# A change to a kernel

A Trainium2 kernel in raw Bass. Each change is traced through the code before it is run; then its result is given, and at the end why.

## The inputs

From the reference program:

~~~python
D_MODEL = 2048
BATCH = 1
SEQ = 256
DEPTH = 1
DEC_BATCH = 8
DEC_SEQ = 1
PAST_LEN = 2048
PAGE_SIZE = 128
D_MIX = D_MODEL
D_S5 = D_MIX // 2
D_M2 = D_MIX - D_S5
S5_CH = 16
S5_GROUPS = D_S5 // S5_CH
S5_N = 64
M2_HEADDIM = 64
M2_HEADS = D_M2 // M2_HEADDIM
M2_NGROUPS = 2
M2_DSTATE = 128
M2_CONV = 4
M2_CHUNK = 128
M2_CONV_DIM = D_M2 + 2 * M2_NGROUPS * M2_DSTATE
D_IN_PROJ = D_S5 + D_M2 + M2_CONV_DIM + M2_HEADS
MEM_LEN = 256
XA_HEADS = 4
XA_HEADDIM = D_MODEL // XA_HEADS
MOE_GROUPS = 4
MOE_PER_GROUP = 8
MOE_EXPERTS = MOE_GROUPS * MOE_PER_GROUP
MOE_TOPK = 2
MOE_FF = D_MODEL // 8
RMS_EPS = 1e-6
kernel_name = 'hymba_s5_ssd_hmoe_decode_step'
~~~

The reference program's inputs, by name, type and shape:

~~~text
x_prompt: float32 [1, 256, 2048]
x_sample: float32 [8, 1, 2048]
mem_prompt: float32 [1, 256, 2048]
state_s5_re: float32 [1, 8, 64, 64]
state_s5_im: float32 [1, 8, 64, 64]
state_ssm: float32 [1, 8, 16, 64, 128]
state_conv: float32 [1, 8, 3, 1536]
cache_mem_k: float32 [1, 8, 256, 4, 512]
cache_mem_v: float32 [1, 8, 256, 4, 512]
norm_mix_w: float32 [1, 2048]
w_in: float32 [1, 2048, 3600]
s5_a_re: float32 [1, 64, 64]
s5_a_im: float32 [1, 64, 64]
s5_log_dt: float32 [1, 64]
s5_b_re: float32 [1, 64, 64, 16]
s5_b_im: float32 [1, 64, 64, 16]
s5_c_re: float32 [1, 64, 16, 64]
s5_c_im: float32 [1, 64, 16, 64]
s5_d: float32 [1, 1024]
s5_glu_w: float32 [1, 1024, 1024]
s5_glu_b: float32 [1, 1024]
s5_norm_w: float32 [1, 1024]
m2_conv_w: float32 [1, 4, 1536]
m2_conv_b: float32 [1, 1536]
m2_dt_bias: float32 [1, 16]
m2_a_log: float32 [1, 16]
m2_d: float32 [1, 16]
m2_norm_w: float32 [1, 1024]
w_out: float32 [1, 2048, 2048]
norm_xa_w: float32 [1, 2048]
norm_mem_w: float32 [1, 2048]
xa_wq: float32 [1, 2048, 2048]
xa_wk: float32 [1, 2048, 2048]
xa_wv: float32 [1, 2048, 2048]
xa_wo: float32 [1, 2048, 2048]
norm_ffn_w: float32 [1, 2048]
router_coarse_w: float32 [1, 2048, 4]
router_coarse_b: float32 [1, 4]
router_fine_w: float32 [1, 2048, 32]
router_fine_b: float32 [1, 32]
moe_w_gate: float32 [1, 32, 2048, 256]
moe_w_up: float32 [1, 32, 2048, 256]
moe_w_down: float32 [1, 32, 256, 2048]
norm_final_w: float32 [2048]
~~~

## The kernel

This version passes the check below. Parts that the changes do not touch are left out, as marked.

~~~python
from contextlib import ExitStack
import math
import concourse.bass as bass
from concourse import mybir
F32, I32, BF16 = mybir.dt.float32, mybir.dt.int32, mybir.dt.bfloat16
ALU = mybir.AluOpType
ACT = mybir.ActivationFunctionType
AX = mybir.AxisListType
P = 128
D = 2048
KB = D // P
TP, TS = 256, 8
# ... lines 13 to 50 left out
    def __init__(self, sem, n=0):
        self.sem, self.base, self.n = sem, n, n
# ... lines 53 to 61 left out
    def at(self, count):
        return self.base + count
# ... lines 64 to 67 left out
def build(nc, I, O):
    Signal.every, Signal.spare = [], []
    ctx = ExitStack()
    with ctx, nc.allow_non_contiguous_dma(reason="small parameters, loaded once"):
# ... lines 72 to 82 left out
        S, H = SH[:, 0:6144], SH[:, 6144:6144 + 28 * T]
# ... lines 84 to 93 left out
        ps = ctx.enter_context(nc.psum_tensor("ps", [P, 8, 512], F32))
# ... lines 95 to 192 left out
        def put_unit(sp, pair, j):
            e = pair * 2 + j % 2
            if j < 4:
                half = j // 2
                for w, name in enumerate(("moe_w_gate", "moe_w_up")):
# ... lines 198 to 328 left out
        with nc.Block() as block:
            @block.sync
            def _(sp):
# ... lines 332 to 344 left out
                for i, name in enumerate(("state_s5_re", "state_s5_im")):
                    load(h0rows[:, i], I[name][0].rearrange("(a b) (t g) n -> (b t) a (g n)", a=2, g=2), s5_in)
                for i, name in enumerate(("s5_b_re", "s5_b_im")):
                    load(braw[:, i], I[name][0].rearrange("(t a) n c -> (a n) t c", a=2), s5_in)
                load_through(sp, 3)
                for i, name in enumerate(("s5_c_re", "s5_c_im")):
# ... lines 351 to 420 left out
            def _(pe):
# ... lines 422 to 448 left out
                def s5_rows():
# ... lines 450 to 455 left out
                    for i, r in enumerate((r_mag, r_turn, r_cor, r_coi, r_ar, r_ai, r_nai)):
# ... lines 457 to 543 left out
            def _(dve):
# ... lines 545 to 603 left out
                for i, (c1, c2, op) in enumerate(((COR, COI, ALU.subtract), (COI, COR, ALU.add))):
# ... lines 605 to 798 left out
        def s5_sync(sp):
# ... lines 800 to 803 left out
            for i, (name, sname) in enumerate((("p_s5_re", "s_s5_re"), ("p_s5_im", "s_s5_im"))):
# ... lines 805 to 1086 left out
  fout.rearrange("p (k n) -> p k n", n=P)).then_inc(fin_stored.sem, fin_stored.up(16))
# ... lines 1088 to 1258 left out
            def _(dve):
# ... lines 1260 to 1266 left out
                for i, src in enumerate((dtk, da)):
# ... lines 1268 to 1377 left out
                for i, (root, x, y, w, done) in enumerate(((root_m2, z, z, m2_wc, m2_normed), (root_s5, sig, u, s5_wc, s5_normed))):
# ... lines 1379 to 1481 left out
        (q_done, q_taken, qt_done, part_ready, rest_ready, qrow_done, qrow_taken, sscore, small_taken, sst_done,
# ... lines 1483 to 1497 left out
        with nc.Block() as block:
# ... lines 1499 to 1543 left out
            def _(pe):
# ... lines 1545 to 1635 left out
                def sums():
                    pe.wait_ge(squares.sem, squares.at(1))
                    parts = (sqA[:, 0, :], last_square)
                    for a in range(2):
                        for i, x in enumerate(parts):
                            nc.tensor.matmul(ps[:, 7, a:a + 1], x[:, a * P:(a + 1) * P], ones[:, 0:1],
                                             start=(i == 0), stop=(i == 1))
                    for i, x in enumerate(parts):
# ... lines 1644 to 1703 left out
            def _(dve):
                st = stepper(dve, "dve")
                v = nc.vector
                def query_rest(h):
# ... lines 1708 to 1712 left out
                    dve.sem_inc(rest_ready.sem, rest_ready.up())
                    n = 96
                    dve.wait_ge(part_ready.sem, part_ready.at(3 * h + 2))
                    v.tensor_tensor(q_rest[n:P, :], q_rest[n:P, :], q_parts[n:P, h % 2, :], ALU.subtract).then_inc(
                        rest_ready.sem, rest_ready.up())
# ... lines 1718 to 1786 left out
            def _(act):
# ... lines 1788 to 1794 left out
                def query_split(h):
# ... lines 1796 to 1799 left out
                    act.wait_ge(rest_ready.sem, rest_ready.at(2 * h + 1))
                    nc.scalar.copy(q_parts[64:P, h % 2, :], q_rest[64:P, :]).then_inc(part_ready.sem, part_ready.up())
                    act.wait_ge(rest_ready.sem, rest_ready.at(2 * h + 2))
# ... lines 1803 to 1865 left out
        Signal.retire((q_done, q_taken, qt_done, part_ready, rest_ready, qrow_done, qrow_taken, sscore, small_taken,
# ... lines 1867 to 1903 left out
        (rw_in, fine_in, wo_done, weighted, xtok_done, part_ready, rest_ready, second_ready, third_ready,
# ... lines 1905 to 1938 left out
        y_sums = work[:, 4204:4216].rearrange("p (a k) -> p a k", a=3)
        y_root = work[:, 4216:4219]
        y_warm = work[:, 4220:4221]
        ROW_BLOCKS = ((0, 0), (0, 1), (1, 0), (1, 1), (0, 2), (2, 0), (2, 1), (1, 2), (2, 2), (3, 2), (3, 0), (3, 1))
        ROW_BANKS = (2, 3, 4, 5, 6, 7, 0, 1)
        OUT_PIECES = ((0, 0), (1, 0), (2, 0), (0, 1), (1, 1), (2, 1))
        (w_row_in, x_final, y_done, y_squared, y_weighted, y_rooted, y_scale, scaled_v, scaled_s, scaled_p,
         out_stored) = (signal(f"final_{n}") for n in (
             "weight_row_loaded", "x_block_ready", "rows_transposed", "rows_squared", "rows_weighted", "root_ready",
             "scale_ready", "second_rows_scaled", "first_rows_scaled", "sample_rows_scaled", "outputs_stored"))
        with nc.Block() as block:
            @block.sync
            def _(sp):
                first, n = G["xa_wo"]
                sp.dma_start(rw[:, :, 0:4], by_rows(I["router_coarse_w"][0])).then_inc(rw_in.sem, rw_in.up(16))
                sp.dma_start(rw[:, :, 4:36], by_rows(I["router_fine_w"][0])).then_inc(fine_in.sem, fine_in.up(16))
                load_through(sp, first + n)
                for j in (4, 5):
                    put_unit(sp, 0, j)
                for j in range(4):
                    sp.wait_ge(*used(first + n - NS + j))
                    put_unit(sp, 0, j)
                with sp.Fori(0, PAIRS - 1) as it:
                    for j in range(UNITS):
                        sp.wait_ge(unit_used.sem, unit_used.at(j + 1 + it * UNITS))
                        put_unit(sp, it + 1, j)
                sp.wait_ge(unit_used.sem, unit_used.at((PAIRS - 1) * UNITS + 1))
                sp.dma_start(w_row, I["norm_final_w"].rearrange("(o n) -> o n", o=1).to_broadcast([P, D])).then_inc(
                    w_row_in.sem, w_row_in.up(16))
                for n, (a, half) in enumerate(OUT_PIECES):
                    cols2 = slice(1024 * half, 1024 * half + 1024)
                    done = scaled_v if a == 1 else scaled_s if a == 0 else scaled_p
                    sp.wait_ge(done.sem, done.at(half + 1))
                    if a < 2:
                        sp.dma_start(O["y_prompt"][0][a * P:(a + 1) * P, cols2], yrows[:, a, cols2]).then_inc(
                            out_stored.sem, out_stored.up(16))
                    else:
                        sp.dma_start(O["y_sample"].rearrange("b s n -> (b s) n")[:, cols2],
                                     yrows[0:TS, 2, cols2]).then_inc(out_stored.sem, out_stored.up(16))
                sp.wait_ge(out_stored.sem, out_stored.at(96))
            @block.gpsimd
            def _(pool):
                st = stepper(pool, "pool")
                gp = nc.gpsimd
                st(gp.iota(places_i, pattern=[[1, CAP]], base=0, channel_multiplier=0))
                st(gp.tensor_copy(places, places_i))
                gp.tensor_copy(eye_b, ident[:, :]).then_inc(eye_ready.sem, eye_ready.up())
                gp.tensor_copy(ones_b, ones[:, :]).then_inc(eye_ready.sem, eye_ready.up())
                gp.tensor_copy(tri_b, tri[:, :]).then_inc(eye_ready.sem, eye_ready.up())
                st(gp.memset(pick_s, 0.0))
                for e in range(2):
                    gp.tensor_copy(pick_s[:, 64 * e + CAP:64 * e + SLOTS], ident[0:TS, 0:TS]).then_inc(
                        eye_ready.sem, eye_ready.up())
                for k in range(1, KB - 1):
                    pool.wait_ge(squares.sem, squares.at(k + 1))
                    if k > 1:
                        pool.wait_ge(squares_added.sem, squares_added.at(k - 1))
                    gp.tensor_tensor(sq[:, 0, :], sq[:, 0, :], sq[:, k, :], ALU.add).then_inc(
                        squares_added.sem, squares_added.up())
                pool.wait_ge(rows_done.sem, rows_done.at(1))
                gp.memset(picked[:, :, :, :, CAP:WIDE], 0.0).then_inc(picks_zeroed.sem, picks_zeroed.up())
                for n in (6, 7):
                    pool.wait_ge(second_ready.sem, second_ready.at(n + 1))
                    gp.tensor_tensor(tok_block(x_parts[2], n), x_rest[:, n % 2], tok_block(x_parts[1], n),
                                     ALU.subtract).then_inc(third_ready.sem, third_ready.up())
                pool.wait_ge(chosen_ready.sem, chosen_ready.at(1))
                pool.wait_ge(st_taken.sem, st_taken.at(1))
                gp.memset(xg[:, :, :, :, SLOTS:WIDE].rearrange("p b k e t -> p (b k e) t"), 0.0).then_inc(
                    sample_slots.sem, sample_slots.up())
                for b in range(3):
                    for e in range(2):
                        gp.tensor_copy(xg[:, b, :, e, CAP:SLOTS], xsT).then_inc(sample_slots.sem, sample_slots.up())
                pool.wait_ge(y_scale.sem, y_scale.at(2))
                pool.wait_ge(y_weighted.sem, y_weighted.at(12))
                for half in range(2):
                    y = yrows[0:TS, 2, 1024 * half:1024 * half + 1024]
                    gp.tensor_scalar(y, y, y_root[0:TS, 2:3], None, ALU.mult).then_inc(scaled_p.sem, scaled_p.up())
            @block.tensor
            def _(pe):
                first = G["xa_wo"][0]
                def logits(k):
                    if k == 0:
                        pe.wait_ge(rw_in.sem, rw_in.n)
                        pe.wait_ge(fine_in.sem, fine_in.n)
                    pe.wait_ge(weighted.sem, weighted.at(k + 1))
                    mm = nc.tensor.matmul(ps[0:36, 4, 0:T], rw[:, k, :], xw[:, k, :], start=(k == 0),
                                          stop=(k == KB - 1))
                    if k == KB - 1:
                        mm.then_inc(rows_done.sem, rows_done.up())
                def tokens_by_row(n):
                    a, k4 = n % 2, n // 2
                    if n >= 2:
                        pe.wait_ge(rest_ready.sem, rest_ready.at(n - 1))
                    pe.wait_ge(weighted.sem, weighted.at(4 * k4 + 4))
                    for k in range(4 * k4, 4 * k4 + 4):
                        mm = nc.tensor.transpose(ps[:, 5 + n % 2, (k % 4) * P:(k % 4 + 1) * P],
                                                 xw[:, k, a * P:(a + 1) * P], ident[:, :])
                    mm.then_inc(xtok_done.sem, xtok_done.up())
                def samples_by_row(k4):
                    if k4:
                        pe.wait_ge(strow_taken.sem, strow_taken.at(k4))
                    for k in range(4 * k4, 4 * k4 + 4):
                        mm = nc.tensor.transpose(ps[0:TS, 7, (k % 4) * P:(k % 4 + 1) * P], xw[:, k, TP:T], ident[:, :])
                    mm.then_inc(strow_done.sem, strow_done.up())
                for k in range(KB):
                    g, o = first + k // 2, k % 2
                    if o == 0:
                        pe.wait_ge(*loaded(g))
                    if k >= 4:
                        pe.wait_ge(block_taken.sem, block_taken.at(8 + k - 3))
                    w = slot(g).rearrange("p (k n) -> p k n", n=256)
                    for d in range(KB):
                        mm = nc.tensor.matmul(ps[:, k % 4, 0:T], w[:, d, o * P:(o + 1) * P], xn[:, d, :],
                                              start=(d == 0), stop=(d == KB - 1))
                    which = wo_done if o == 0 else slab_used
                    mm.then_inc(which.sem, which.up())
                    if k == 4:
                        pe.wait_ge(eye_ready.sem, eye_ready.at(5))
                        nc.tensor.matmul(ps[:, 7, 504:504 + TS], pick_s, pick_s[:, CAP:SLOTS], start=True,
                                         stop=True).then_inc(ss_done.sem, ss_done.up())
                    if k >= 2:
                        logits(k - 2)
                    if k >= 5 and (k - 5) % 4 < 2:
                        tokens_by_row(2 * ((k - 5) // 4) + (k - 5) % 4)
# ... lines 2063 to 2071 left out
                for a in range(3):
                    n = P if a < 2 else TS
                    for i, x in enumerate(parts):
# ... lines 2075 to 2100 left out
                with pe.If(crowd > CAP):
# ... lines 2102 to 2106 left out
                    mm.then_inc(gt_done.sem, 1)
                    pe.wait_ge(gt_taken.sem, gt_taken.at(1))
                    pe.wait_ge(second_ready.sem, second_ready.at(8))
                    pe.wait_ge(third_ready.sem, third_ready.at(8))
                    pe.wait_ge(st_taken.sem, st_taken.at(1))
                    for a in range(3):
                        n = P if a < 2 else TS
                        mm = nc.tensor.matmul(ps[:, 3, a * P:a * P + n], root[0:n, a:a + 1].to_broadcast([n, P]),
                                              ident[0:n, 0:n], start=True, stop=True)
                    mm.then_inc(xn_done.sem, 1)
                    for k in range(KB):
                        if k >= 4:
                            pe.wait_ge(xn_taken.sem, xn_taken.at(k - 2))
                        for a in range(2):
                            for part in range(3):
                                mm = nc.tensor.matmul(ps[:, 4 + k % 4, a * P:(a + 1) * P],
                                                      x_parts[part][:, a, k * P:(k + 1) * P], eye_b,
                                                      start=(part == 0), stop=(part == 2))
                        mm.then_inc(xn_done.sem, 1)
                    pe.wait_ge(xn_taken.sem, xn_taken.at(KB + 2))
                    for e in range(EXPERTS):
                        if e >= 4:
                            pe.wait_ge(gb_taken.sem, gb_taken.at(e - 3))
                        nc.tensor.matmul(ps[:, 4 + e % 4, 0:T], ident[0:32, e:e + 1].to_broadcast([32, P]),
                                         gT, start=True, stop=True).then_inc(gb_done.sem, gb_done.up())
                    pe.wait_ge(gb_taken.sem, gb_taken.at(EXPERTS))
                    with pe.Fori(0, PAIRS) as it:
                        for e in range(2):
                            pe.wait_ge(unit_loaded[e].sem, it * 32 + 32)
                            pe.wait_ge(unit_loaded[2 + e].sem, it * 32 + 32)
                            for which in range(2):
                                if which == 0:
                                    pe.wait_ge(silu_ready.sem, silu_ready.at(2 * e + 2 + it * 4))
                                else:
                                    pe.wait_ge(mid_ready.sem, mid_ready.at(e + 1 + it * 2))
                                for f in range(2):
                                    for k in range(KB):
                                        w = gate_up_unit(e, k // 8)[:, which, k % 8, f * P:(f + 1) * P]
                                        mm = nc.tensor.matmul(ps[:, 2 * which + f, 0:T], w, xn[:, k, :],
                                                              start=(k == 0), stop=(k == KB - 1))
                                    mm.then_inc(half_done.sem, 1)
                        pe.wait_ge(half_done.sem, half_done.at(8 + it * 8))
                        pe.sem_inc(unit_used.sem, 4)
                        pe.wait_ge(unit_loaded[4].sem, it * 16 + 16)
                        pe.wait_ge(unit_loaded[5].sem, it * 16 + 16)
                        pe.wait_ge(mid_ready.sem, mid_ready.at(3 + it * 2))
                        for d in range(KB):
                            pe.wait_ge(down_taken.sem, down_taken.at(d + 1 + it * 16))
                            for j in range(4):
                                mm = nc.tensor.matmul(ps[:, 4 + d % 4, 0:T],
                                                      down_unit(j // 2)[:, j % 2, d * P:(d + 1) * P],
                                                      mid_d[:, j, :], start=(j == 0), stop=(j == 3))
                            mm.then_inc(down_done.sem, 1)
                        pe.wait_ge(down_done.sem, down_done.at(16 + it * 16))
                        pe.sem_inc(unit_used.sem, 2)
                def last_bank(d):
                    return (6, 7, 0, 1)[d % 4]
                def gather(q, half):
# ... lines 2165 to 2175 stand in the diff
                            for part in range(3):
                                for a in range(2):
                                    mm = nc.tensor.matmul(
                                        ps[:, 6 + f % 2, (k % 2) * 4 * CAP:(k % 2 + 1) * 4 * CAP],
                                        x_parts[part][:, a, k * P:(k + 1) * P],
                                        picked[:, q % 2, a, :, 0:CAP],
                                        start=(part == 0 and a == 0), stop=(part == 2 and a == 1))
                        mm.then_inc(fill_done.sem, 1)
                def gate_up(p):
                    pe.wait_ge(fill_taken.sem, fill_taken.at(16 * (p // 2 + 1)))
                    if p:
                        pe.wait_ge(g_mid_ready.sem, g_mid_ready.at(p))
                    else:
                        pe.wait_ge(sample_slots.sem, sample_slots.at(7))
                    for half in range(2):
                        for e in range(2):
                            pe.wait_ge(unit_loaded[2 * half + e].sem, 32 * (p + 1))
                        for k in range(8 * half, 8 * half + 8):
                            for e in range(2):
                                mm = nc.tensor.matmul(ps[64 * e:64 * e + 64, 0, :], xg[:, p % 3, k, e, :],
                                                      gate_up_unit(e, half)[:, :, k % 8, :],
                                                      start=(k == 0), stop=(k == KB - 1), tile_position=(0, 64 * e))
                                if k % 8 == 7:
                                    mm.then_inc(unit_used.sem, 1)
                def scatter(p):
                    last = p == PAIRS - 1
                    if not last:
                        pe.wait_ge(outs_taken.sem, outs_taken.at(4 * p + 4))
                    for d in range(KB):
                        if last and d % 4 == 0:
                            pe.wait_ge(outs_taken.sem, outs_taken.at(4 * p + d // 4 + 1))
                        if d >= 4:
                            if last:
                                pe.wait_ge(x_final.sem, x_final.at(d - 3))
                            else:
                                pe.wait_ge(scatter_taken.sem, scatter_taken.at(16 * p + d - 3))
                        for i in range(3):
                            mm = nc.tensor.matmul(ps[:, last_bank(d) if last else 2 + d % 4, 0:T],
                                                  out_parts[i][:, d * P:(d + 1) * P],
                                                  slot_of[:, p % 2, :], start=(i == 0), stop=(i == 2))
                        mm.then_inc(scatter_done.sem, 1)
                def slots(p):
                    pe.wait_ge(picked_ready.sem, picked_ready.at(p // 2 + 1))
                    if p == 0:
                        pe.wait_ge(scl_ready.sem, scl_ready.at(1))
                    else:
                        pe.wait_ge(midt_taken.sem, midt_taken.at(p))
                    e = 2 * (p % 2)
                    own = [picked[:, p // 2 % 2, a, e:e + 2, :].rearrange("p e t -> p (e t)") for a in range(2)]
                    for a in range(2):
                        nc.tensor.matmul(ps[:, 1, a * P:(a + 1) * P], own[a], eye_b, start=True, stop=True)
                    for a in range(3):
                        n = P if a < 2 else TS
                        mm = nc.tensor.matmul(ps[:, 1, TP:TP + 12], own[a] if a < 2 else pick_s,
                                              scl[0:n, a, 2 * p:2 * p + 2, :].rearrange("p e c -> p (e c)"),
                                              start=(a == 0), stop=(a == 2))
                    mm.then_inc(slots_done.sem, 1)
                def middle(p):
                    pe.wait_ge(g_mid_ready.sem, g_mid_ready.at(p + 1))
                    for f in range(2):
                        mm = nc.tensor.transpose(ps[:, 1, f * P:(f + 1) * P], g_mid[:, f * P:(f + 1) * P], ident[:, :])
                    mm.then_inc(midt_done.sem, 1)
                def down(p):
                    pe.wait_ge(unit_loaded[4].sem, 16 * (p + 1))
                    pe.wait_ge(unit_loaded[5].sem, 16 * (p + 1))
                    pe.wait_ge(midt_taken.sem, midt_taken.at(p + 1))
                    for n in range(4):
                        if p:
                            pe.wait_ge(scatter_taken.sem, scatter_taken.at(16 * p - 3 + n))
                        for f in range(2):
                            for e in range(2):
                                mm = nc.tensor.matmul(ps[64 * e:64 * e + 64, 2 + n, :],
                                                      g_midT[:, f * P + 64 * e:f * P + 64 * e + 64],
                                                      down_unit(e)[:, f, 512 * n:512 * n + 512],
                                                      start=(f == 0), stop=(f == 1), tile_position=(0, 64 * e))
                                if n == 3 and f == 1:
                                    mm.then_inc(unit_used.sem, 1)
                        if n < 3:
                            mm.then_inc(outs_done.sem, 1)
                with pe.Else():
                    gather(0, 0)
                    gather(0, 1)
                    slots(0)
                    for p in range(PAIRS):
                        gate_up(p)
                        if p:
                            scatter(p - 1)
                        middle(p)
                        if p // 2 < QUADS - 1:
                            gather(p // 2 + 1, p % 2)
                        if p + 1 < PAIRS:
                            slots(p + 1)
                        down(p)
                    scatter(PAIRS - 1)
                for n, (k4, a) in enumerate(ROW_BLOCKS):
                    rows = P if a < 2 else TS
                    pe.wait_ge(x_final.sem, x_final.at(4 * k4 + 4 if n < 4 else KB))
                    if n >= 8:
                        pe.wait_ge(y_weighted.sem, y_weighted.at(n - 7))
                    for k in range(4 * k4, 4 * k4 + 4):
                        mm = nc.tensor.transpose(ps[0:rows, ROW_BANKS[n % 8], (k % 4) * P:(k % 4 + 1) * P],
                                                 XT[:, k, a * P:a * P + rows], ident[:, :])
                    mm.then_inc(y_done.sem, y_done.up())
            @block.scalar
            def _(act):
                def first_part(n):
                    act.wait_ge(xtok_done.sem, xtok_done.at(n + 1))
                    nc.scalar.copy(tok_block(x_parts[0], n), tok_bank(5 + n % 2)).then_inc(
                        part_ready.sem, part_ready.up())
                def second_part(n):
                    act.wait_ge(rest_ready.sem, rest_ready.at(n + 1))
                    nc.scalar.copy(tok_block(x_parts[1], n), x_rest[:, n % 2]).then_inc(
                        second_ready.sem, second_ready.up())
                def sample_rows(k4):
                    act.wait_ge(strow_done.sem, strow_done.at(k4 + 1))
                    nc.scalar.copy(xs_tok[:, :, 32 * k4:32 * k4 + 32], tok_bank(7, TS)).then_inc(
                        strow_taken.sem, strow_taken.up())
                for k in range(KB):
                    act.wait_ge(block_taken.sem, block_taken.at(8 + k + 1))
                    nc.scalar.activation(xw[:, k, :], XT[:, k, :], ACT.Copy, scale=w_ffn[:, k:k + 1]).then_inc(
                        weighted.sem, weighted.up())
                    nc.scalar.activation(sq[:, k, :] if k < KB - 1 else last_square, XT[:, k, :], ACT.Square).then_inc(
                        squares.sem, squares.up())
                    if k == KB - 1:
                        act.wait_ge(rows_done.sem, rows_done.at(1))
                        nc.scalar.copy(lgT, ps[0:36, 4, 0:T]).then_inc(rows_taken.sem, rows_taken.up())
                        act.wait_ge(r_sums.sem, r_sums.at(1))
                        nc.scalar.activation(root[:, 0:2], ps[:, 1, 0:2], ACT.Sqrt, scale=1.0 / D,
                                             bias=eps_c[:, 0:1])
                        nc.scalar.activation(root[0:TS, 2:3], ps[0:TS, 1, 2:3], ACT.Sqrt, scale=1.0 / D,
                                             bias=eps_c[0:TS, 0:1]).then_inc(r_root.sem, r_root.up())
                    if k >= 5 and (k - 5) % 4 < 2:
                        first_part(2 * ((k - 5) // 4) + (k - 5) % 4)
                    if k >= 6 and (k - 6) % 4 < 2:
                        second_part(2 * ((k - 6) // 4) + (k - 6) % 4)
                    if k >= 7 and k % 4 == 3:
# ... lines 2312 to 2326 stand in the diff
                    act.sem_inc(silu_ready.sem, 2)
                    with act.Fori(0, PAIRS) as it:
                        for e in range(2):
                            for f in range(2):
                                act.wait_ge(half_done.sem, half_done.at(4 * e + f + 1 + it * 8))
                                if f == 0:
                                    act.wait_ge(sg_gated.sem, sg_gated.at(e + 1 + it * 2))
                                nc.scalar.activation(sg[:, e, f, :], ps[:, f, 0:T], ACT.Silu).then_inc(
                                    silu_ready.sem, 1)
                def take_gathered(q, half):
                    for n in range(4 * half, 4 * half + 4):
                        f = 8 * q + n
                        act.wait_ge(fill_done.sem, fill_done.at(f + 1))
                        filled = ps[:, 6 + f % 2, 0:8 * CAP].rearrange("p (k e t) -> p k e t", k=2, e=4)
                        for c in range(2):
                            nc.scalar.copy(xg[:, (2 * q + c) % 3, 2 * n:2 * n + 2, :, 0:CAP],
                                           filled[:, :, 2 * c:2 * c + 2, :]).then_inc(fill_taken.sem, 1)
                def silu(p):
                    act.wait_ge(unit_used.sem, unit_used.at(6 * p + 4))
                    act.wait_ge(slots_taken.sem, slots_taken.at(p + 1))
                    if p:
                        act.wait_ge(g_mid_ready.sem, g_mid_ready.at(p))
                    nc.scalar.activation(g_silu, ps[:, 0, 0:FF], ACT.Silu,
                                         scale=slot_scale[:, p % 2, 0:1]).then_inc(g_silu_ready.sem, 1)
                def take_transposes(p):
                    act.wait_ge(midt_done.sem, midt_done.at(p + 1))
                    nc.scalar.copy(g_midT, ps[:, 1, 0:2 * P]).then_inc(midt_taken.sem, 1)
                def second_of_down(p, n):
                    act.wait_ge(outs_rest.sem, outs_rest.at(4 * p + n + 1))
                    nc.scalar.copy(out_parts[1][:, 512 * n:512 * n + 512],
                                   out_rest[:, 512 * n:512 * n + 512]).then_inc(outs_second.sem, 1)
                def take_down(p):
                    for n in range(4):
                        if n < 3:
                            act.wait_ge(outs_done.sem, outs_done.at(3 * p + n + 1))
                        else:
                            act.wait_ge(unit_used.sem, unit_used.at(6 * p + 6))
                        if p:
                            act.wait_ge(scatter_done.sem, scatter_done.at(16 * p))
                        nc.scalar.copy(out_parts[0][:, 512 * n:512 * n + 512], ps[:, 2 + n, :]).then_inc(outs_first.sem, 1)
                        if p == PAIRS - 1 and n:
                            second_of_down(p, n - 1)
                    for n in range(3 if p == PAIRS - 1 else 0, 4):
                        second_of_down(p, n)
                with act.Else():
                    take_gathered(0, 0)
                    take_gathered(0, 1)
                    for p in range(PAIRS):
                        silu(p)
                        take_transposes(p)
                        if p // 2 < QUADS - 1:
                            take_gathered(p // 2 + 1, p % 2)
                        take_down(p)
                act.wait_ge(y_scale.sem, y_scale.at(1))
                nc.scalar.activation(y_warm, eps_c[:, 0:1], ACT.Sqrt, scale=1.0 / D, bias=eps_c[:, 0:1])
                for n, (k4, a) in enumerate(ROW_BLOCKS):
                    rows = P if a < 2 else TS
                    act.wait_ge(y_done.sem, y_done.at(n + 1))
                    nc.scalar.activation(yrows[0:rows, a, 512 * k4:512 * k4 + 512], ps[0:rows, ROW_BANKS[n % 8], :],
# ... lines 2386 to 2396 left out
            def _(dve):
                st = stepper(dve, "dve")
                v = nc.vector
                tt = v.tensor_tensor
                three = lambda lo, n: rt[:, lo:lo + 3 * n].rearrange("p (a n) -> p a n", a=3)
                ce, cm, ohg, rank, t24, m = three(0, 4), three(12, 1), three(16, 4), three(32, 8), three(256, 8), \
                    three(60, 1)
                lf, oh1, oh2, m1, m2, e2 = three(128, 8), three(160, 8), three(192, 8), three(90, 1), \
                    three(93, 1), three(96, 1)
                g1, g2, gc = three(100, 1), three(104, 1), three(108, 1)
                big = rt[:, 300:396].rearrange("p (a g j) -> p a g j", a=3, g=GROUPS_X)
                def wide(x, n):
                    return x.to_broadcast([P, 3, n])
                def first_max(out, x, mx, n):
                    st(v.tensor_reduce(mx, x, AX.X, ALU.max))
                    st(tt(out, x, wide(mx, n), ALU.is_equal))
                    st(tt(out, out, rank[:, :, 0:n], ALU.mult))
                    st(v.tensor_reduce(m, out, AX.X, ALU.max))
                    st(tt(out, out, wide(m, n), ALU.is_equal))
                def rest(n):
                    if n >= 2:
                        dve.wait_ge(second_ready.sem, second_ready.at(n - 1))
                        if n >= 4:
                            dve.wait_ge(third_ready.sem, third_ready.at(n - 1))
                    dve.wait_ge(part_ready.sem, part_ready.at(n + 1))
                    tt(x_rest[:, n % 2], tok_bank(5 + n % 2), tok_block(x_parts[0], n), ALU.subtract).then_inc(
                        rest_ready.sem, rest_ready.up())
                def third_part(n):
                    dve.wait_ge(second_ready.sem, second_ready.at(n + 1))
                    tt(tok_block(x_parts[2], n), x_rest[:, n % 2], tok_block(x_parts[1], n), ALU.subtract).then_inc(
                        third_ready.sem, third_ready.up())
                st(v.memset(lg, 0.0))
                st(v.memset(root, 1.0))
                v.memset(y_sums, 1.0).then_inc(y_scale.sem, y_scale.up())
                for i in range(8):
                    ins = v.memset(rank[:, :, i:i + 1], 8.0 - i)
                st(ins)
                first = G["xa_wo"][0]
                for k in range(KB):
                    if k == 5:
                        dve.wait_ge(ss_done.sem, ss_done.at(1))
                        for b in range(2):
                            v.tensor_copy(slot_of[:, b, TP:T], ps[:, 7, 504:504 + TS]).then_inc(
                                ss_taken.sem, ss_taken.up())
                    if k % 2 == 0:
                        dve.wait_ge(wo_done.sem, wo_done.at(k // 2 + 1))
                    else:
                        dve.wait_ge(*used(first + k // 2))
                    tt(XT[:, k, :], XT[:, k, :], ps[:, k % 4, 0:T], ALU.add).then_inc(block_taken.sem, block_taken.up())
                    if k >= 5 and (k - 5) % 4 < 2:
                        rest(2 * ((k - 5) // 4) + (k - 5) % 4)
                    if k >= 7 and (k - 7) % 4 < 2:
                        third_part(2 * ((k - 7) // 4) + (k - 7) % 4)
                dve.wait_ge(r_root.sem, r_root.at(1))
                st(v.reciprocal(root, root))
                dve.wait_ge(lg_done.sem, lg_done.at(1))
                for a in range(3):
                    n = P if a < 2 else TS
                    ins = v.scalar_tensor_tensor(lg[0:n, a, :], ps[0:n, 0, 36 * a:36 * a + 36], root[0:n, a:a + 1],
                                                 r_b[0:n, :], ALU.mult, ALU.add)
                st(ins)
# ... lines 2458 to 2470 stand in the diff
                st(v.scalar_tensor_tensor(t24, oh1, -3.0e38, lf, ALU.mult, ALU.add))
                first_max(oh2, t24, m2, 8)
                tt(e2, m2, m1, ALU.subtract).then_inc(r_arg.sem, r_arg.up())
                st(tt(t24, oh1, oh2, ALU.add))
                for a in range(2):
# ... lines 2476 to 2481 stand in the diff
                   chosen.rearrange("p a g j -> p a (g j)"), ALU.mult)
                st(v.tensor_reduce(busiest_f, ps[:, 2, 64:96], AX.X, ALU.max))
                v.tensor_copy(busiest, busiest_f).then_inc(busiest_ready.sem, busiest_ready.up())
                st(v.tensor_scalar(place, place, 1.0, None, ALU.subtract))
                def pick(q):
                    v.tensor_tensor(picked[:, q % 2, :, :, 0:CAP], places.unsqueeze(1).unsqueeze(1).to_broadcast([P, 2, 4, CAP]),
                                    place[:, :, 4 * q:4 * q + 4].unsqueeze(3).to_broadcast([P, 2, 4, CAP]),
# ... lines 2489 to 2494 stand in the diff
                st(v.tensor_scalar(g1, e2, 1.0, None, ALU.add))
                st(tt(g1, g1, gc, ALU.mult))
                st(v.reciprocal(g1, g1))
                st(tt(g2, g1, e2, ALU.mult))
                st(tt(oh1, oh1, wide(g1, 8), ALU.mult))
                st(tt(oh2, oh2, wide(g2, 8), ALU.mult))
                st(tt(oh1, oh1, oh2, ALU.add))
                for a in range(3):
                    ins = tt(gates_tok[:, a], oh1[:, a, :].unsqueeze(1).to_broadcast([P, 4, 8]),
                             ohg[:, a, :].unsqueeze(2).to_broadcast([P, 4, 8]), ALU.mult)
                ins.then_inc(gate_ready.sem, gate_ready.up())
                dve.wait_ge(gate_ready.sem, gate_ready.at(1))
                by_row = root.unsqueeze(2).to_broadcast([P, 3, EXPERTS])
                v.tensor_copy(rg[:, :, :, 0], by_row)
                st(tt(rg[:, :, :, 1], gates_te, by_row, ALU.mult))
                flat = lambda x: x.rearrange("p a e w -> p (a e w)")
                part = [scl.rearrange("p a e (w q) -> p (a e w) q", q=3)[:, :, i] for i in range(3)]
                st(v.tensor_copy(part[0], flat(rg)))
                st(tt(flat(rg_rest), flat(rg), part[0], ALU.subtract))
                st(v.tensor_copy(part[1], flat(rg_rest)))
                tt(part[2], flat(rg_rest), part[1], ALU.subtract).then_inc(scl_ready.sem, scl_ready.up())
                dve.wait_ge(busiest_ready.sem, busiest_ready.at(1))
                crowd = dve.value_load(busiest[0:1, 0:1], min_val=0, max_val=TP)
                with dve.If(crowd > CAP):
                    dve.wait_ge(gt_done.sem, gt_done.at(1))
                    v.tensor_copy(gT, ps[0:32, 2, 0:T]).then_inc(gt_taken.sem, 1)
                    dve.wait_ge(xn_done.sem, xn_done.at(1))
                    v.tensor_copy(rstd[:, 0:T], ps[:, 3, 0:T]).then_inc(xn_taken.sem, 1)
                    dve.wait_ge(xn_taken.sem, xn_taken.at(1))
                    for k in range(KB):
                        dve.wait_ge(xn_done.sem, xn_done.at(k + 2))
                        v.tensor_tensor(xn[:, k, 0:TP], ps[:, 4 + k % 4, 0:TP], rstd[:, 0:TP], ALU.mult).then_inc(
                            xn_taken.sem, 1)
                    dve.wait_ge(st_taken.sem, st_taken.at(1))
                    dve.wait_ge(sample_slots.sem, sample_slots.at(7))
                    v.tensor_tensor(xn[:, :, TP:T], xsT, rstd[:, TP:T].unsqueeze(1).to_broadcast([P, KB, TS]),
                                    ALU.mult).then_inc(xn_taken.sem, 1)
                    for e in range(EXPERTS):
                        dve.wait_ge(gb_done.sem, gb_done.at(e + 1))
                        v.tensor_copy(Gb[:, e, :], ps[:, 4 + e % 4, 0:T]).then_inc(gb_taken.sem, gb_taken.up())
                    dve.wait_ge(gb_taken.sem, gb_taken.at(EXPERTS))
                    dve.sem_inc(sg_gated.sem, 2)
                    dve.sem_inc(mid_ready.sem, 1)
                    dve.sem_inc(down_taken.sem, 4)
                    with dve.Fori(0, PAIRS) as it:
                        for e in range(2):
                            s = sg[:, e]
                            dve.wait_ge(silu_ready.sem, silu_ready.at(2 * e + 4 + it * 4))
                            gate = Gb[:, bass.ds(it * 2 + e, 1), :].to_broadcast([P, 2, T])
                            v.tensor_tensor(s, s, gate, ALU.mult).then_inc(gated_s.sem, 1)
                            dve.wait_ge(gated_s.sem, gated_s.at(e + 1 + it * 2))
                            dve.wait_ge(half_done.sem, half_done.at(4 * e + 4 + it * 8))
                            v.tensor_tensor(mid_d[:, 2 * e:2 * e + 2, :], s, ps[:, 2:4, 0:T], ALU.mult).then_inc(
                                mid_ready.sem, 1)
                            dve.wait_ge(mid_ready.sem, mid_ready.at(e + 2 + it * 2))
                            dve.sem_inc(sg_gated.sem, 1)
                        for d in range(KB):
                            dve.wait_ge(down_done.sem, down_done.at(d + 1 + it * 16))
# ... lines 2553 to 2609 left out
                for n, (k4, a) in enumerate(ROW_BLOCKS):
# ... lines 2611 to 2642 left out
~~~

## The check

Each version is built for the chip and then run in the instruction-level simulator with its race detector on. The run must end, and the outputs must be finite and agree with the reference within bounds. A version can fail by a data race, a semaphore race, a deadlock, NaN or inf, wrong values, a read of memory that it has not written, or a refusal by the build. The simulator fills memory that was never written with NaN and refuses most reads of bytes that still belong to an earlier tile.

## Change 1, to the kernel above

~~~diff
--- before.py
+++ after.py
@@ -2165,11 +2165,14 @@
                     if half == 0:
                         pe.wait_ge(picked_ready.sem, picked_ready.at(q + 1))
                         if q == 0:
-                            pe.wait_ge(second_ready.sem, second_ready.at(8))
-                            pe.wait_ge(third_ready.sem, third_ready.at(8))
+                            pe.wait_ge(second_ready.sem, second_ready.at(6))
+                            pe.wait_ge(third_ready.sem, third_ready.at(6))
                             pe.wait_ge(st_taken.sem, st_taken.at(1))
                     for n in range(4 * half, 4 * half + 4):
                         f = 8 * q + n
+                        if f == 6:
+                            pe.wait_ge(second_ready.sem, second_ready.at(8))
+                            pe.wait_ge(third_ready.sem, third_ready.at(8))
                         if f >= 2:
                             pe.wait_ge(fill_taken.sem, fill_taken.at(2 * (f - 1)))
                         for k in range(2 * n, 2 * n + 2):
@@ -2312,15 +2315,15 @@
                         sample_rows((k - 7) // 4)
                 first_part(6)
                 first_part(7)
-                second_part(6)
-                second_part(7)
                 sample_rows(3)
                 act.wait_ge(r_arg.sem, r_arg.at(1))
                 nc.scalar.activation(rt[:, 0:12], rt[:, 0:12], ACT.Exp).then_inc(r_exp.sem, r_exp.up())
                 act.wait_ge(r_arg.sem, r_arg.at(2))
                 nc.scalar.activation(rt[:, 96:99], rt[:, 96:99], ACT.Exp).then_inc(r_exp.sem, r_exp.up())
+                second_part(6)
                 act.wait_ge(st_done.sem, st_done.at(1))
                 nc.scalar.copy(xsT.rearrange("p k b -> p (k b)"), ps[:, 7, 0:P]).then_inc(st_taken.sem, st_taken.up())
+                second_part(7)
                 act.wait_ge(busiest_ready.sem, busiest_ready.at(1))
                 crowd = act.value_load(busiest[0:1, 0:1], min_val=0, max_val=TP)
                 with act.If(crowd > CAP):
@@ -2458,13 +2461,11 @@
                 third_part(5)
                 first_max(ohg, lg[:, :, 0:4], cm, 4)
                 tt(ce, lg[:, :, 0:4], wide(cm, 4), ALU.subtract).then_inc(r_arg.sem, r_arg.up())
-                rest(6)
                 fine = lg[:, :, 4:36].rearrange("p a (g j) -> p a g j", g=GROUPS_X)
                 for a in range(3):
                     ins = tt(big[:, a], fine[:, a], ohg[:, a, :].unsqueeze(2).to_broadcast([P, 4, 8]), ALU.mult)
                 st(ins)
                 st(tt(lf, big[:, :, 0, :], big[:, :, 1, :], ALU.add))
-                rest(7)
                 st(tt(lf, lf, big[:, :, 2, :], ALU.add))
                 st(tt(lf, lf, big[:, :, 3, :], ALU.add))
                 first_max(oh1, lf, m1, 8)
@@ -2476,6 +2477,7 @@
                     ins = tt(chosen[:, a], t24[:, a, :].unsqueeze(1).to_broadcast([P, 4, 8]),
                              ohg[:, a, :].unsqueeze(2).to_broadcast([P, 4, 8]), ALU.mult)
                 ins.then_inc(chosen_ready.sem, chosen_ready.up())
+                rest(6)
                 dve.wait_ge(counts_done.sem, counts_done.at(1))
                 dve.wait_ge(chosen_ready.sem, chosen_ready.at(1))
                 tt(place, ps[:, 2, 0:64].rearrange("p (a e) -> p a e", a=2),
@@ -2489,6 +2491,7 @@
                                     ALU.is_equal).then_inc(picked_ready.sem, 1)
                 dve.wait_ge(picks_zeroed.sem, picks_zeroed.at(1))
                 pick(0)
+                rest(7)
                 dve.wait_ge(r_exp.sem, r_exp.at(1))
                 st(v.tensor_reduce(gc, ce, AX.X, ALU.add))
                 dve.wait_ge(r_exp.sem, r_exp.at(2))
~~~

### Trace

1. Hunks in order.
 - PE `gather`: for q=0 the `second_ready` and `third_ready` waits drop from 8 to 6, and waits for 8 are added at f == 6. This touches `x_parts` and PSUM banks 6 and 7.
 - ACT: `second_part(6)` moves after the second Exp, and `second_part(7)` moves after the `xsT` copy. This touches `x_parts[1]`, `x_rest`, `rest_ready` and `second_ready`.
 - DVE, first hunk: `rest(6)` and `rest(7)` leave the routing arithmetic.
 - DVE, second hunk: `rest(6)` lands after the `chosen_ready` increment.
 - DVE, third hunk: `rest(7)` lands after `pick(0)`. The two rests read `tok_bank(5)` and `tok_bank(6)` and write `x_rest[:, 0]` and `x_rest[:, 1]`.

2. Does the gather read token blocks too early? Block n is written by `tokens_by_row` with k4 = n // 2, so blocks 0 to 5 hold k = 0..11 and blocks 6 and 7 hold k = 12..15. Fill f reads k = 2f and 2f+1 at q=0. f=0 reads k 0,1; f=3 reads k 6,7; f=5 reads k 10,11. f=6 reads k 12,13 and f=7 reads k 14,15, both behind the added waits for 8. For `x_parts[0]`, `first_part(7)` precedes the `xsT` copy on the in-order ACT queue, and `st_taken.at(1)` covers it. The operand reads are ordered.

3. Can the moved waits form a cycle? `second_part(6)` needs `rest_ready` 7. DVE reaches `rest(6)` after both `r_arg` increments, and ACT serves those Exps without needing the rests. DVE then waits on `counts_done`, whose PE producer is in left-out lines. `pick(0)` needs `picks_zeroed`, which Pool raises before its `second_ready.at(7)` wait. `rest(7)` needs `second_ready` 6, `third_ready` 6 and `part_ready` 8, all from earlier parts. `second_part(7)` follows, then Pool's `third_ready` 8. PE at f=6 waits for that 8, and f=2..5 need `fill_taken` from ACT after `second_part(7)`. No printed line closes a loop.

4. Is `x_rest` reused safely? `rest(6)` waits `third_ready.at(5)`, so block 4 has left slot 0. `rest(7)` waits `third_ready.at(6)`, so block 5 has left slot 1. Pool's subtractions wait `second_ready` 7 and 8, each after the matching rest. Both slots are protected.

5. Who else uses the banks that the late rests read? `tok_bank(5 + n % 2)` makes `rest(6)` read bank 5 and `rest(7)` read bank 6. The gather writes `ps[:, 6 + f % 2, ...]`, so f=0 at q=0 writes bank 6, with `start=True` on its first matmul. Its `fill_taken` wait exists only for f >= 2.

6. What orders f=0 after `rest(7)`? Before the change, `second_ready.at(8)` did: `second_part(7)` waits `rest_ready.at(8)`. Now the waits are:
 - `picked_ready.at(1)`: raised by `pick(0)`, which is issued before `rest(7)`.
 - `second_ready.at(6)` and `third_ready.at(6)`: blocks up to 5 only.
 - `st_taken.at(1)`: follows `second_part(6)`, therefore only `rest_ready` 7.
 None implies `rest_ready` 8. `rest(7)` follows `pick(0)` on DVE, and PE is released by the same `pick(0)` completion.

7. Do the columns or quadrants separate them? Token block 7 spans four 128-column pieces on all 128 partitions, and the fill writes 8*CAP columns from column 0 on partitions of the same bank. The Trainium skill's PSUM page says a TensorE write and a VectorE read of one bank and quadrant at once collide even at disjoint columns. Here the columns overlap as well, so `rest(7)` could subtract from gathered data.

8. Could another path save it? The crowded branch keeps both waits for 8 before it writes banks 4 to 7, so it is ordered. In the Else branch `gather(0, 0)` comes first. PE lines 2075 to 2100 are left out, but a wait there for `rest_ready` 8 would sit beside the counts that `pick(0)` itself needs; none is printed. Bank 5 is not written by the fills, and `rest(6)` is covered through `st_taken` anyway. Bank 7 at f=1 is covered by `st_taken` for the sample transposes.

9. Weighing: the one fault is PE fill 0 into bank 6 against DVE's `rest(7)` read, unordered and close in time. Wrong values would only follow from it. The forecast is that the race detector reports bank 6 first.

Verdict before the run: it fails with a data race (chance of passing: 4 in 100).

### Result

The version failed with a data race.

~~~text
PsumBankConflict: PSUM bank conflict (core 0): PE WRITE(ps) and the earlier DVE READ(ps) both use PSUM bank 6, partitions 0-31, and nothing orders them: the earlier instruction is DVE instruction #1343 and engine PE is only synchronized with DVE instructions through #1342.
Prior Instruction I-11506 : DVE TensorTensor wait:S[input_columns1_loaded]>=33 out=[dt.float32@work_set+3336:[[4240, 128], [1, 512]]] in=[dt.float32@ps_set+3072:[[4096, 128], [1, 16], [16, 32]], dt.bfloat16@M_set+2144:[[24832, 128], [128, 16], [1, 32]]] op=AluOpType.subtract  update:S[input_columns0_loaded]++1
Current Instruction I-7553 :  PE Matmult wait:S[sample_state_decayed]>=69 out=[dt.float32@ps_set+3072:[[4096, 128], [1, 192]]] in=[dt.bfloat16@SH_set+24576:[[27072, 128], [64, 4], [1, 48]], dt.bfloat16@M_set:[[24832, 128], [1, 128]]] start_tensor_calc=True stop_tensor_calc=False tile_size=(128, 128) tile_position=(0, 0) 
~~~

## Trying a fix

Steps 5 and 6 found it: PE fill 0's start=True matmul writes bank 6, DVE #1343 is `rest(7)` reading it, and the synchronized #1342 is `pick(0)`. A repair must make `gather(0, 0)` wait for the eighth `rest_ready`; the later splits can stay overlapped.

~~~diff
--- before.py
+++ after.py
@@ -2166,4 +2166,5 @@
                         pe.wait_ge(picked_ready.sem, picked_ready.at(q + 1))
                         if q == 0:
+                            pe.wait_ge(rest_ready.sem, rest_ready.at(8))
                             pe.wait_ge(second_ready.sem, second_ready.at(6))
                             pe.wait_ge(third_ready.sem, third_ready.at(6))
~~~

The eighth `rest_ready` increment is the completion of `rest(7)`, so fill 0 follows its bank 6 read. `rest(7)` needs only `second_ready` 6, `third_ready` 6 and `part_ready` 8, none from the gather, so no cycle forms, and no counts change. The remaining risk is a left-out alias: `xg` is now written before Pool's last subtractions finish, and the first conflict could have hidden that. Otherwise a pass is likely. Chance of passing: 85 in 100.

The patched version failed with a data race.

~~~text
RaceCondition: Single-core race (core 0)
READ(M) without proper synchronization with prior op WRITE(M) which is Activation instruction #689, but this READ is only synchronized with Activation instructions through #688.
Prior Instruction I-10669 : ACT TensorCopy wait:S[input_columns0_loaded]>=33 out=[dt.bfloat16@M_set+6240:[[24832, 128], [128, 16], [1, 32]]] in=[dt.float32@work_set+3336:[[4240, 128], [1, 512]]]  update:S[ssd_y_taken]++1
Current Instruction I-7557 :  PE Matmult out=[dt.float32@ps_set+3072:[[4096, 128], [1, 192]]] in=[dt.bfloat16@SH_set+24832:[[27072, 128], [64, 4], [1, 48]], dt.bfloat16@M_set+6144:[[24832, 128], [1, 128]]] start_tensor_calc=False stop_tensor_calc=False tile_size=(128, 128) tile_position=(0, 0) 
~~~

### A second try, on top of the first

Bank 6 no longer shows; the first patch fell short, since a second fault shows. ACT #689 is `second_part(7)`: its output M+6240 is 4096 + 2048 + 96, so part 1, a = 1, offset 96, as 16 runs of 32 elements with step 128. PE reads 128 elements from M+6144: part 1, a = 1, k = 0. Elements 96 to 127 are block 7's. Step 2's mapping is wrong: a token block puts 32 columns into every 128-column slice, so even fill 0 reads blocks 6 and 7. Waits for 6, with 8 only at f == 6, leave the reads of block 7 unordered, and `x_parts[2]` has the same slip. A repair must put both waits for 8 before fill 0. `second_ready` 8 implies `rest_ready` 8, so the added wait becomes redundant. The ACT and DVE moves stay.

~~~diff
--- before.py
+++ after.py
@@ -2166,13 +2166,9 @@
                         pe.wait_ge(picked_ready.sem, picked_ready.at(q + 1))
                         if q == 0:
-                            pe.wait_ge(rest_ready.sem, rest_ready.at(8))
-                            pe.wait_ge(second_ready.sem, second_ready.at(6))
-                            pe.wait_ge(third_ready.sem, third_ready.at(6))
+                            pe.wait_ge(second_ready.sem, second_ready.at(8))
+                            pe.wait_ge(third_ready.sem, third_ready.at(8))
                             pe.wait_ge(st_taken.sem, st_taken.at(1))
                     for n in range(4 * half, 4 * half + 4):
                         f = 8 * q + n
-                        if f == 6:
-                            pe.wait_ge(second_ready.sem, second_ready.at(8))
-                            pe.wait_ge(third_ready.sem, third_ready.at(8))
                         if f >= 2:
                             pe.wait_ge(fill_taken.sem, fill_taken.at(2 * (f - 1)))
~~~

Every split is complete before fill 0 reads any slice, and bank 6 is covered through `second_part(7)`. No cycle forms: `rest(7)`, `second_part(7)` and Pool's last subtraction need nothing from the gather. `xg` writes again follow those subtractions. What remains is a conflict of the later rests or Pool's later `x_rest` reads with scratch that DVE writes afterwards, such as `rg_rest`, whose placement is not printed. That is the smaller likelihood. Chance of passing: 86 in 100.

The patched version passed the check.

The run confirms that waits for 8 before fill 0, with the later rests and second parts kept, pass the check; nothing ran on a chip. The patch cures both faults. It takes back the whole PE hunk, and with it the overlap of fills 0 to 5 with the last splits. The first try's "the later splits can stay overlapped" is false: fill 0 reads them. Its "The remaining risk" named only `xg`; the fault lay in `x_parts`.

## Why change 1 failed

Two rules decide the case. The first is the bank rule in step 7, from the Trainium skill's PSUM page. Before the change, `second_ready.at(8)` stood ahead of fill 0, and through `second_part(7)` it implied the eighth rest.

The second is that a matmul operand must be wholly written before it is read. The same `second_ready.at(8)`, with `third_ready.at(8)`, protected `x_parts[1]` and `x_parts[2]`. Each fill reads whole 128-column slices, and every token block writes a part of every slice of its own `a`. No fill can therefore read parts 1 and 2 before the splits of blocks 6 and 7 are complete, and placing the waits at any later fill leaves earlier reads unordered. The part 0 matmuls of fill 0 read only `x_parts[0]` and do not need those splits; they need bank 6 free, which `rest_ready` 8 gives. The second try's "must put both waits for 8 before fill 0" is therefore sufficient but a little stricter than the rule.

The first try's run separated the two faults: with the rest ordered and the split waits still at 6, bank 6 was no longer reported and the operand race was.

A chip could be harmed by the bank conflict: for accesses that overlap in time the PSUM page gives a collision error and wrong data. The unordered operand reads could put stale values into the sums.

The trace in hindsight. The forecast named the first message rightly. Steps 5 and 6 decided it.
Step 2 is false in "The operand reads are ordered". It takes "blocks 6 and 7 hold k = 12..15" for the slices that the fills read, but those k are the transposes' sources, not the columns a block writes. The printed `xs_tok[:, :, 32 * k4:32 * k4 + 32]` hinted at the layout; `tok_block` itself is left out, and step 2 guessed it. The first message already printed the strides, yet the first try kept the f == 6 waits.
Step 9's "the one fault" is false for the same reason, and so is "Wrong values would only follow from it": the first try's run showed a second fault, whose stale operands could also give wrong values. The patched version has neither. The messages also settle step 8's doubt: no unprinted PE wait ordered fill 0 after the eighth rest.

To carry over. When a wait is lowered or moved past a loop's first trips, list every access it ordered, including another engine's PSUM read of a reused bank. Take from the view's strides, not from the source index, which columns each block writes.
